# Hybrid layer: memory attention, mLSTM, forgetting attention, gated merge, output projection, FFN

A Trainium2 kernel in raw Bass, and a series of changes to it. Each change is traced through the code, then its result is given.

The SP queue streams weights in units of two K tiles into four `w_raw` slots; the scalar engine rounds each unit into `w_hi`, the remainder goes to `w_lo`, and the PE waits for `split_done` before using a unit. For every K tile the PE accumulates three products, high by high, high by low and low by high, into two of the four `acc` banks, and alternate jobs alternate between bank pairs. The vector engine empties each finished job in `finish_job` and counts it in `acc_read`, which lets the PE reuse the banks. The attention steps of the previous head group, and the transposes that turn finished tiles into operands, run at fixed units between the matmuls through the four `att` banks. Explicit semaphores with counts computed from unit, job and group numbers order the engines, and `link` orders vector instructions among themselves.

## The inputs

The reference program's inputs, by name, type and shape:

~~~text
x: float32 [1, 256, 2048]
mem: float32 [1, 256, 2048]
norm_mix: float32 [1, 2048]
w_in: float32 [1, 2048, 14352]
b_in: float32 [1, 14352]
conv_w: float32 [1, 4, 2048]
conv_b: float32 [1, 2048]
mlstm_norm: float32 [1, 1024]
norm_mem: float32 [1, 2048]
w_mem_kv: float32 [1, 2048, 2048]
w_br_fox: float32 [1, 1024, 2048]
w_br_mlstm: float32 [1, 1024, 2048]
w_br_mem: float32 [1, 1024, 2048]
w_out: float32 [1, 2048, 2048]
norm_ffn: float32 [1, 2048]
w_ffn_in: float32 [1, 2048, 11264]
w_ffn_out: float32 [1, 5632, 2048]
norm_final: float32 [2048]
~~~

## The kernel

This version passes the check below. Parts that the changes do not touch are left out, as marked.

~~~python
from contextlib import ExitStack
import concourse.bass as bass
from concourse import mybir
F32 = mybir.dt.float32
F32R = mybir.dt.float32r
ALU = mybir.AluOpType
ACT = mybir.ActivationFunctionType
AX_X = mybir.AxisListType.X
P = 128
SEQ = 256
TT = SEQ // P
D = 2048
KD = D // P
NCOL = 512
UK = 2
NT = D // NCOL
EPS = 1e-6
MEM_LEN = 256
FOX_H, FOX_D = 8, 128
ML_H, ML_D = 4, 256
MEM_H, MEM_D = 4, 256
W = 1024
KW = W // P
D_FF = -(-8 * D // (3 * 256)) * 256
FT = D_FF // NCOL
FT_A = (FT + 1) // 2
RING = 4
LEAD = RING - 1
GROUPS = 4
GC = W // GROUPS
FOX_Q, FOX_F = 0, 3 * W
ML_Q = FOX_F + FOX_H
ML_V = ML_Q + 2 * W
ML_I = ML_Q + 3 * W
ML_O = ML_I + 2 * ML_H
MEM_Q = ML_O + W
GATES = MEM_Q + W
SMALL = FOX_H + 2 * ML_H
class Job:
    def __init__(self, lhs, kts, width, loads=1):
        self.lhs, self.kts, self.width, self.loads = lhs, kts, width, loads
        self.units = kts // UK
class Phase:
    def __init__(self, name, jobs, iters):
        self.name, self.jobs, self.iters = name, jobs, iters
        self.units = [(j, k) for j, job in enumerate(jobs) for k in range(job.units)]
def phases():
    out = [
        Phase("mem", [Job("mem", KD, NCOL, 2), Job("u", KD, GC)], GROUPS),
        Phase("ml", [Job("u", KD, NCOL, 2), Job("u", KD, NCOL, 2)], GROUPS),
        Phase("fox", [Job("u", KD, NCOL, 2), Job("u", KD, GC)], GROUPS),
        Phase("merge", [Job("u", KD, NCOL, 2), Job("y_mem", KW, NCOL), Job("u", KD, NCOL),
                        Job("y_ml", KW, NCOL), Job("u", KD, NCOL), Job("y_fox", KW, NCOL)], NT),
        Phase("out", [Job("merged", KD, NCOL, 2)] + [Job("merged", KD, NCOL)] * (NT - 1), 1),
        Phase("ffn_a", [Job("u", KD, NCOL), Job("u", KD, NCOL)], FT_A),
        Phase("down_a", [Job("hidden", FT_A * NCOL // P, NCOL)] * NT, 1),
        Phase("ffn_b", [Job("u", KD, NCOL), Job("u", KD, NCOL)], FT - FT_A),
        Phase("down_b", [Job("hidden", (FT - FT_A) * NCOL // P, NCOL)] * NT, 1),
    ]
    unit = job = 0
    loads = [0] * RING
    for p in out:
        p.unit0, p.job0, p.loads0 = unit, job, list(loads)
        p.per_slot = [sum(p.jobs[j].loads for j, _ in p.units[s::RING]) for s in range(RING)]
        loads = [a + b * p.iters for a, b in zip(loads, p.per_slot)]
        unit += len(p.units) * p.iters
        job += len(p.jobs) * p.iters
        assert len(p.units) % RING == 0 and len(p.jobs) % 2 == 0
    for p, q in zip(out, out[1:]):
        assert p.iters == 1 or p.jobs[0].loads == q.jobs[0].loads
    return out, unit
PHASES, UNITS = phases()
PHASE = {p.name: p for p in PHASES}
LINKS = {"mem": 2, "ml": 8, "fox": 5, "merge": 6, "ffn_a": 0, "ffn_b": 0}
class Chain:
    def __init__(self, engine, sem, links):
        self.engine, self.sem, self.links, self.n, self.turn = engine, sem, links, 0, None
    def link(self, instruction):
        instruction.then_inc(self.sem, 1)
        self.n += 1
        value = self.n if self.turn is None else self.turn + self.n
        self.engine.wait_ge(self.sem, value)
    def enter(self, i, first, phase):
        self.per = self.links[phase]
        self.turn, self.at = (i - first) * self.per, self.n
    def leave(self, turns):
        assert self.n - self.at == self.per, (self.n - self.at, self.per)
        self.n, self.turn = self.at + self.per * turns, None
def peeled(i):
    return isinstance(i, int)
def run_phases(engine, iteration, chain=None):
# ... lines 92 to 100 left out
def hybrid_layer(nc, x, mem, norm_mix, w_in, b_in, conv_w, conv_b, mlstm_norm, norm_mem, w_mem_kv,
# ... lines 102 to 104 left out
    def at(name, shape, dt, offset):
        return nc.alloc_sbuf_tensor_at(name, shape, dt, offset=offset)
# ... lines 107 to 114 left out
    with ctx:
        def sem(name):
            return ctx.enter_context(nc.semaphore(name))
# ... lines 118 to 130 left out
        KB = 1024
# ... lines 132 to 179 left out
        V_MIX, V_MEM, V_FFN, V_CB, V_CW = 0, KD, 2 * KD, 3 * KD, 4 * KD
# ... lines 181 to 183 left out
        acc = ctx.enter_context(nc.psum_tensor("acc", [P, 4, NCOL], F32))
        att = ctx.enter_context(nc.psum_tensor("att", [P, 4, NCOL], F32))
        raw_full = [sem(f"raw_full{s}") for s in range(RING)]
        hi_done, split_done, unit_used = sem("hi_done"), sem("split_done"), sem("unit_used")
        acc_read = sem("acc_read")
        bias_full = [sem("bias_full0"), sem("bias_full1")]
        consts, vecs_in, vecs_turned, vecs_done = sem("consts"), sem("vecs_in"), sem("vecs_turned"), sem("vecs_done")
        mem_here, x_here, small_here, small_bias_here, res_here, final_here = (
            sem("mem_here"), sem("x_here"), sem("small_here"), sem("small_bias_here"), sem("res_here"), sem("final_here"))
        start_turned, start_hi, start_lo = sem("start_turned"), sem("start_hi"), sem("start_lo")
        squared, mean_sq, rooted, rstd_done = sem("squared"), sem("mean_sq"), sem("rooted"), sem("rstd_done")
        small_hi_done, small_split, small_mm, small_act, small_dve, small_pe = (
            sem("small_hi_done"), sem("small_split"), sem("small_mm"), sem("small_act"), sem("small_dve"),
            sem("small_pe"))
        step_pe = {b: sem(f"{b}_step_pe") for b in ("mem", "ml", "fox")}
        step_dve = {b: sem(f"{b}_step_dve") for b in ("mem", "ml", "fox")}
        step_act = {b: sem(f"{b}_step_act") for b in ("mem", "ml", "fox")}
        y_hi = {b: sem(f"{b}_y_hi") for b in ("mem", "ml", "fox")}
# ... lines 202 to 207 left out
        PE_STEPS = {"mem": 4, "ml": 4, "fox": 5}
        DVE_STEPS = {"mem": 4, "ml": 6, "fox": 5}
        ACT_STEPS = {"mem": 3, "ml": 7, "fox": 4}
        TILE0 = {"merge": 0, "out": NT, "ffn_a": 2 * NT, "ffn_b": 2 * NT + FT_A}
        def iteration_units(phase, i):
            for u, (j, k) in enumerate(phase.units):
                yield i * len(phase.units) + (phase.unit0 + u), u % RING, u, j, phase.jobs[j], k
        def job_number(phase, i, j):
            return i * len(phase.jobs) + (phase.job0 + j)
        def pair(w, first, step, i, rows):
            v = w[:, first:first + 2 * step].rearrange("(k p) (g c) -> p k g c", p=P, g=2)
            return v[:, rows, :, bass.ds(i * GC, GC)]
        def flat(w, cols, rows):
            return w.rearrange("(k p) c -> p k c", p=P)[:, rows, cols]
        def source(phase, i, j, k):
            rows = slice(k * UK, (k + 1) * UK)
            if phase.name == "mem":
                return pair(w_mem_kv[0], 0, W, i, rows) if j == 0 else \
                    flat(w_in[0], bass.ds(i * GC + MEM_Q, GC), rows)
            if phase.name == "ml":
                return pair(w_in[0], ML_Q, W, i, rows) if j == 0 else pair(w_in[0], ML_V, ML_O - ML_V, i, rows)
            if phase.name == "fox":
                return pair(w_in[0], FOX_Q, W, i, rows) if j == 0 else \
                    flat(w_in[0], bass.ds(i * GC + 2 * W, GC), rows)
            if phase.name == "merge":
                b = 2 - j // 2
                if j % 2 == 0:
                    return flat(w_in[0], bass.ds(i * NCOL + (GATES + b * D), NCOL), rows)
                return flat((w_br_fox, w_br_mlstm, w_br_mem)[b][0], bass.ds((i - 1) * NCOL + NCOL, NCOL), rows)
            if phase.name == "out":
                return flat(w_out[0], slice(j * NCOL, (j + 1) * NCOL), rows)
            tile0 = 0 if phase.name.endswith("a") else FT_A
            if phase.name.startswith("ffn"):
                return flat(w_ffn_in[0], bass.ds(i * NCOL + (tile0 * NCOL + j * D_FF), NCOL), rows)
            kt0 = tile0 * NCOL // P
            rows = slice(kt0 + k * UK, kt0 + (k + 1) * UK)
            return flat(w_ffn_out[0], slice(j * NCOL, (j + 1) * NCOL), rows)
        def bias_of(phase, j):
            if phase.name == "mem":
                return (1, 0, 1) if j == 1 else None
            if phase.name in ("ml", "fox"):
                return (j, 0, 1)
            if phase.name == "merge" and j % 2 == 0:
                return ((j // 2) % 2, j // 4, 2 - (j // 2) % 2)
            return None
        BIAS0 = {"mem": (0, 0), "ml": (0, GROUPS), "fox": (GROUPS, 2 * GROUPS), "merge": (2 * GROUPS, 3 * GROUPS)}
        def bias_number(phase, i, j):
            slot, k, per = bias_of(phase, j)
            return slot, i * per + (BIAS0[phase.name][slot] + k)
# ... lines 257 to 269 left out
        def _(sp):
            def iteration(phase, i, prev):
                for n, slot, u, j, job, k in iteration_units(phase, i):
                    if k == 0 and bias_of(phase, j):
                        bslot, number = bias_number(phase, i, j)
                        if not (peeled(i) and phase.unit0 == 0):
                            sp.wait_ge(acc_read, job_number(phase, i, j) - 1)
                        sp.dma_start(bias[:, bslot, 0:job.width] if job.width != NCOL or phase.name == "merge" else
                                     bias[:, bslot, :].rearrange("p (g c) -> p g c", g=2),
                                     bias_source(phase, i, j)).then_inc(bias_full[bslot], 16)
                    if not (peeled(i) and phase.unit0 == 0 and u < RING):
                        sp.wait_ge(split_done, n - (RING - 1))
                    src = source(phase, i, j, k)
                    if job.loads == 1:
                        sp.dma_start(w_raw[:, slot, :, 0:job.width], src).then_inc(raw_full[slot], 16)
                    else:
                        for g in range(2):
                            half = src[:, :, g, :] if len(src.shape) == 4 else src[:, :, g * GC:(g + 1) * GC]
                            sp.dma_start(w_raw[:, slot, :, g * GC:(g + 1) * GC], half).then_inc(raw_full[slot], 16)
                    if phase.name == "out" and u == 2 * LEAD:
                        sp.wait_ge(unit_used, PHASE["out"].unit0)
                        sp.dma_start(res[:], x[0].rearrange("(t p) c -> p t c", p=P)).then_inc(res_here, 16)
                        sp.dma_start(g_final[:], norm_final.partition_broadcast(P)).then_inc(final_here, 16)
            run_phases(sp, iteration)
            for n in range(NT):
                for t in range(TT):
                    sp.wait_ge(final_done, n * TT + t + 1)
                    sp.dma_start(out[0, t * P:(t + 1) * P, n * NCOL:(n + 1) * NCOL],
                                 res[:, t, n * NCOL:(n + 1) * NCOL]).then_inc(stored, 16)
            sp.wait_ge(stored, 16 * NT * TT)
        @block.gpsimd
        def _(pool):
# ... lines 302 to 318 left out
        def _(pe):
            def turn(dst, src):
                return pe.matmul(dst, src, ident[0:src.shape[0], 0:src.shape[0]], is_transpose=True)
            def start_group(g):
                if g == 0:
                    pe.wait_ge(mem_here, 16)
                if g == KD // 2:
                    pe.wait_ge(x_here, 16)
                if g >= 4:
                    pe.wait_ge(start_lo, g - 3)
                src = mem_in if g < KD // 2 else x_in
                for k in range(2):
                    kt = (2 * g + k) % KD
                    for t in range(TT):
                        last = turn(att[:, g % 4, k * SEQ + t * P:k * SEQ + (t + 1) * P],
                                    src[:, t, kt * P:(kt + 1) * P])
                last.then_inc(start_turned, 1)
# ... lines 336 to 355 left out
                    turn(att[:, 3, t * ML_H:(t + 1) * ML_H], a_ml[:, t * P:(t + 1) * P])
                for t in range(TT):
                    last = turn(att[:, 2, t * ML_H:(t + 1) * ML_H], fm_ml[:, t * P:(t + 1) * P])
                last.then_inc(small_pe, 1)
            def mem_turn_qk(a):
                pe.wait_ge(acc_read, a * 2 + (PHASE["mem"].job0 + 2))
                for d in range(2):
                    for t in range(TT):
                        turn(att[:, 0, d * SEQ + t * P:d * SEQ + (t + 1) * P], buf_b[:, t, 0, d * P:(d + 1) * P])
                        last = turn(att[:, 1, d * SEQ + t * P:d * SEQ + (t + 1) * P],
                                    buf_a[:, t, d * P:(d + 1) * P])
                last.then_inc(step_pe["mem"], 1)
            def mem_scores(a):
                pe.wait_ge(step_dve["mem"], a * DVE_STEPS["mem"] + 1)
                pe.wait_ge(step_act["mem"], a * ACT_STEPS["mem"] + 1)
# ... lines 371 to 375 left out
                last.then_inc(step_pe["mem"], 1)
            def mem_turn_p(a):
                pe.wait_ge(step_dve["mem"], a * DVE_STEPS["mem"] + 3)
                for m in range(2):
# ... lines 380 to 382 left out
                last.then_inc(step_pe["mem"], 1)
            def mem_values(a):
                pe.wait_ge(step_dve["mem"], a * DVE_STEPS["mem"] + 4)
                for e in range(2):
# ... lines 387 to 390 left out
                last.then_inc(step_pe["mem"], 1)
            def ml_turn_qk(a):
                pe.wait_ge(acc_read, a * 2 + (PHASE["ml"].job0 + 2))
                for g in range(4):
                    for t in range(TT):
                        last = turn(att[:, g // 2, (g % 2) * SEQ + t * P:(g % 2) * SEQ + (t + 1) * P],
                                    buf_a[:, t, g * P:(g + 1) * P])
                last.then_inc(step_pe["ml"], 1)
            def ml_scores(a):
                pe.wait_ge(step_dve["ml"], a * DVE_STEPS["ml"] + 2)
                for s, cols, ts in ((0, slice(0, SEQ), slice(0, SEQ)), (1, slice(SEQ, SEQ + P), slice(P, SEQ))):
                    for d in range(2):
                        pe.matmul(att[:, 2, cols], buf_t[:, 2 + d, s * P:(s + 1) * P], buf_t[:, d, ts],
                                  start=(d == 0), stop=(d == 1))
                last = pe.matmul(att[:, 3, 0:SEQ], plus_one[:], buf_f[0:ML_H, 0, :], start=True, stop=True)
                last.then_inc(step_pe["ml"], 1)
            def ml_values(a):
                pe.wait_ge(step_dve["ml"], a * DVE_STEPS["ml"] + 4)
                p_t = buf_p[:, 2:4, :].rearrange("p a b -> p (a b)")
# ... lines 410 to 413 left out
                last.then_inc(step_pe["ml"], 1)
            def ml_turn_y(a):
                pe.wait_ge(step_dve["ml"], a * DVE_STEPS["ml"] + 6)
                for e in range(2):
# ... lines 418 to 420 left out
                last.then_inc(step_pe["ml"], 1)
            def fox_turn_qk(a):
                pe.wait_ge(acc_read, a * 2 + (PHASE["fox"].job0 + 2))
                for h in range(2):
                    for g in range(2):
                        for t in range(TT):
                            last = turn(att[:, h, g * SEQ + t * P:g * SEQ + (t + 1) * P],
                                        buf_a[:, t, g * GC + h * P:g * GC + (h + 1) * P])
                last.then_inc(step_pe["fox"], 1)
            def fox_scores(a):
                pe.wait_ge(step_dve["fox"], a * DVE_STEPS["fox"] + 2)
                pe.wait_ge(step_act["fox"], a * ACT_STEPS["fox"] + 1)
                for h in range(2):
                    for t, cols, n in ((0, slice(0, P), P), (1, slice(P, P + SEQ), SEQ)):
                        pe.matmul(att[:, 2 + h, cols], buf_x[:, 2 * h, t * P:(t + 1) * P],
                                  buf_x[:, 2 * h + 1, 0:n], start=True, stop=False)
                        last = pe.matmul(att[:, 2 + h, cols], minus_one[:], buf_f[:, h, 0:n],
                                         start=False, stop=True)
                    last.then_inc(step_pe["fox"], 1)
            def fox_turn_p(a):
                pe.wait_ge(step_dve["fox"], a * DVE_STEPS["fox"] + 4)
                for h in range(2):
# ... lines 443 to 445 left out
                last.then_inc(step_pe["fox"], 1)
            def fox_values(a):
                pe.wait_ge(step_dve["fox"], a * DVE_STEPS["fox"] + 5)
                pe.wait_ge(step_act["fox"], a * ACT_STEPS["fox"] + 4)
                for h in range(2):
                    p_t = buf_t[:, 2 * h:2 * h + 2, :].rearrange("p a b -> p (a b)")
                    pe.matmul(att[:, 2, h * SEQ:(h + 1) * SEQ], buf_b[:, 0, 0, h * P:(h + 1) * P],
                              p_t[:, 0:SEQ], start=True, stop=False)
                    last = pe.matmul(att[:, 2, h * SEQ + P:(h + 1) * SEQ], buf_b[:, 1, 0, h * P:(h + 1) * P],
                                     p_t[:, SEQ:SEQ + P], start=False, stop=True)
                last.then_inc(step_pe["fox"], 1)
            def turn_tile(src, q, jobs):
                pe.wait_ge(acc_read, jobs)
                for b in range(2):
                    for k in range(2):
                        for t in range(TT):
                            last = turn(att[:, b, k * SEQ + t * P:k * SEQ + (t + 1) * P],
                                        src[:, t, (2 * b + k) * P:(2 * b + k + 1) * P])
                    last.then_inc(tile_turned, 1)
            def tile_split(q):
                pe.wait_ge(tile_lo, q * 2 + 2)
            def y_split(b):
                def wait(a):
                    pe.wait_ge(y_done[b], a + 1)
                return wait
            ATTENTION = {"mem": {0: mem_turn_qk, 2: mem_scores, 4: mem_turn_p, 6: mem_values, 9: y_split("mem")},
                         "ml": {0: ml_turn_qk, 5: ml_scores, 8: ml_values, 12: ml_turn_y, 15: y_split("ml")},
                         "fox": {0: fox_turn_qk, 3: fox_scores, 7: fox_turn_p, 10: fox_values, 13: y_split("fox")}}
            def after_unit(phase, i, prev, u):
                if prev is None:
                    if 4 + u < KD:
                        start_group(4 + u)
                elif prev.name in ATTENTION:
                    if u in ATTENTION[prev.name]:
                        ATTENTION[prev.name][u](GROUPS - 1 if peeled(i) else i - 1)
                if phase.name == "ml" and prev.name == "mem":
                    for at_unit, do in ((8, small_products), (10, small_turn), (12, small_back)):
                        if u == at_unit:
                            do()
                    if u == 15:
                        pe.wait_ge(small_dve, 4)
                        pe.wait_ge(small_act, 3)
                q = tile_turned_in(phase, i, prev, u, 1)
                if q is not None:
                    turn_tile(*q)
                q = tile_turned_in(phase, i, prev, u, 5)
                if q is not None:
                    tile_split(q[1])
            def tile_turned_in(phase, i, prev, u, place):
                jobs = job_number(phase, i, phase.units[u][0])
                j, k = phase.units[u]
                if k != place:
                    return None
                if phase.name == "merge" and prev is phase and j == 0:
                    return merged, i - 1, jobs
                if phase.name == "out":
                    if j == 0:
                        return merged, NT - 1, jobs
                    return res[:, :, (j - 1) * NCOL:j * NCOL], NT + j - 1, jobs
                if phase.name == "ffn_a" and prev.name == "out" and j == 0:
                    return res[:, :, (NT - 1) * NCOL:NT * NCOL], 2 * NT - 1, jobs
                if phase.name in ("ffn_a", "ffn_b") and prev is phase and j == 0:
                    return buf_a, i + (TILE0[phase.name] - 1), jobs
                if phase.name in ("down_a", "down_b") and j == 0:
                    return buf_a, TILE0["ffn_a"] + (FT_A if phase.name == "down_a" else FT) - 1, jobs
                return None
            def ready_operand(phase, i, prev, j, k):
                if prev is None:
                    pe.wait_ge(start_lo, (KD // UK) * j + k + 1)
                if phase.name == "merge" and prev.name == "fox" and j == 5 and k == 0:
                    pe.wait_ge(y_done["fox"], GROUPS)
                if phase.name == "merge" and prev.name == "fox" and j == 1 and k == 0:
                    pe.wait_ge(y_done["mem"], GROUPS)
                    pe.wait_ge(y_done["ml"], GROUPS)
                per_tile = NCOL // P // UK
                if phase.name == "out" and j == 0 and k in (0, (NT - 1) * per_tile):
                    pe.wait_ge(tile_lo, 2 * (NT - 1 if k == 0 else NT))
                if phase.name == "ffn_a" and prev.name == "out" and j == 0 and k in (0, (NT - 1) * per_tile):
                    pe.wait_ge(tile_lo, 2 * (2 * NT - 1 if k == 0 else 2 * NT))
                if phase.name in ("down_a", "down_b") and j == 0:
                    tiles = phase.jobs[0].kts * P // NCOL
                    done = TILE0["ffn_a"] + (FT_A if phase.name == "down_a" else FT)
                    if k in (0, (tiles - 1) * per_tile):
                        pe.wait_ge(tile_lo, 2 * (done - 1 if k == 0 else done))
            def iteration(phase, i, prev):
                for n, slot, u, j, job, k in iteration_units(phase, i):
                    if k == 0 and prev is not None:
                        pe.wait_ge(acc_read, job_number(phase, i, j) - 1)
                    ready_operand(phase, i, prev, j, k)
                    pe.wait_ge(split_done, n + 1)
                    hi, lo = lhs[job.lhs]
                    for kk in range(UK):
                        kt = k * UK + kk
                        for t in range(TT):
                            for a, b in ((hi, w_hi), (hi, w_lo), (lo, w_hi)):
                                last = pe.matmul(acc[:, 2 * (j % 2) + t, 0:job.width],
                                                 a[:, kt, t * P:(t + 1) * P], b[:, slot, kk, 0:job.width],
                                                 start=(kt == 0 and a is hi and b is w_hi),
                                                 stop=(kt == job.kts - 1 and a is lo))
                    last.then_inc(unit_used, 1)
                    after_unit(phase, i, prev, u)
            pe.wait_ge(consts, 1)
            pe.wait_ge(vecs_in, 96)
            turn(att[:, 3, 0:P], vec_rows[:])
            turn(att[:, 3, P:P + KW], ml_rows[:]).then_inc(vecs_turned, 1)
            for g in range(3):
                start_group(g)
            pe.wait_ge(vecs_done, 1)
            start_group(3)
            run_phases(pe, iteration)
        @block.scalar
        def _(act):
            def round_unit(n, slot, number, width, first):
                act.wait_ge(raw_full[slot], number * 16)
                if not first:
                    act.wait_ge(unit_used, n - (RING - 1))
                act.activation(w_hi[:, slot, :, 0:width], w_raw[:, slot, :, 0:width], ACT.Copy).then_inc(hi_done, 1)
            def start_group(g):
                act.wait_ge(start_turned, g + 1)
                hi = mem_hi if g < KD // 2 else u_hi
                for k in range(2):
                    kt = (2 * g + k) % KD
                    gain = (V_MEM if g < KD // 2 else V_MIX) + kt
                    last = act.activation(hi[:, kt, :], att[:, g % 4, k * SEQ:(k + 1) * SEQ], ACT.Copy,
                                          scale=vec[:, gain:gain + 1])
                last.then_inc(start_hi, 1)
# ... lines 572 to 581 left out
            def small_round():
                act.wait_ge(small_here, 32)
                act.activation(small_hi[:], small_raw[:], ACT.Copy).then_inc(small_hi_done, 1)
            def small_log():
# ... lines 586 to 670 left out
            def square_tile(which, n, ready):
                act.wait_ge(ready[0], ready[1])
                for t in range(TT):
                    act.activation(scratch[:], res[:, t, n * NCOL:(n + 1) * NCOL], ACT.Square,
                                   accum_out=ssq[:, which, t, n:n + 1]).then_inc(squared, 1)
                    if not (n == NT - 1 and t == TT - 1 and which == 3):
                        act.wait_ge(squared, (which * TT if which < 2 else 2 * TT + (which - 2) * TT * NT) + n * TT + t + 1)
            ATTENTION = {"mem": {0: mem_k, 2: mem_exp, 6: mem_y},
                         "ml": {0: ml_pad, 2: ml_sigmoids, 5: ml_exp, 9: ml_square, 12: ml_y},
                         "fox": {0: fox_qk, 3: fox_exp, 7: fox_p, 10: fox_y}}
            def after_unit(phase, i, prev, u, n):
                last_of_job = u + 1 == len(phase.units) or phase.units[u + 1][1] == 0
                if prev is None:
                    if 4 + u < KD:
                        start_group(4 + u)
                    if u == 5:
                        square_start(0)
                    if u == 6:
                        root(0)
                    if u == 12:
                        square_start(1)
                    if u == 13:
                        root(1)
                elif prev.name in ATTENTION:
                    if u in ATTENTION[prev.name]:
                        ATTENTION[prev.name][u](GROUPS - 1 if peeled(i) else i - 1)
                if phase.name == "ml" and prev.name == "mem":
                    for at_unit, do in ((6, small_round), (9, small_log), (12, small_floor)):
                        if u == at_unit:
                            do()
                if phase.name == "merge":
                    if u == 1 and prev.name == "merge":
                        tile_hi_part(merged_hi, (i - 1) * 4, i - 1)
                    if last_of_job and phase.units[u][0] % 2 == 0:
                        j = phase.units[u][0] // 2
                        act.wait_ge(acc_read, job_number(phase, i, 2 * j) + 1)
                        act.activation(gate[:], gate[:], ACT.Sigmoid).then_inc(gate_done, 1)
                if phase.name == "out":
                    j = u // (KD // UK)
                    if u % (KD // UK) == 1:
                        if j == 0:
                            tile_hi_part(merged_hi, (NT - 1) * 4, NT - 1)
                        else:
                            tile_hi_part(u_hi, (j - 1) * 4, NT + j - 1, V_FFN)
                    if last_of_job:
                        square_tile(2, j, (acc_read, job_number(phase, i, j) + 1))
                if phase.name in ("ffn_a", "ffn_b"):
                    if u == 1:
                        if prev.name == "out":
                            tile_hi_part(u_hi, (NT - 1) * 4, 2 * NT - 1, V_FFN)
                        elif prev is phase:
                            tile_hi_part(h_hi, (i - 1) * 4, i + (TILE0[phase.name] - 1))
                    if prev.name == "out" and u == 3:
                        root(2)
                    if last_of_job and phase.units[u][0] == 0:
                        act.wait_ge(unit_used, n + 1)
                        act.wait_ge(rstd_done, 3)
                        for t in range(TT):
                            act.activation(gate[:, t, :], acc[:, t, :], ACT.Sigmoid,
                                           scale=rstd[:, 2, t:t + 1]).then_inc(ffn_sig, 1)
                if phase.name in ("down_a", "down_b"):
                    if u == 1:
                        tiles = FT_A if phase.name == "down_a" else FT - FT_A
                        q = TILE0["ffn_a"] + (FT_A if phase.name == "down_a" else FT) - 1
                        tile_hi_part(h_hi, (tiles - 1) * 4, q)
                    if last_of_job and phase.name == "down_b":
                        j = phase.units[u][0]
                        square_tile(3, j, (acc_read, job_number(phase, i, j) + 1))
# ... lines 739 to 757 left out
            def iteration(phase, i, prev):
                for n, slot, u, j, job, k in iteration_units(phase, i):
                    ahead(phase, i, u)
                    after_unit(phase, i, prev, u, n)
            act.dma_start(mem_in[:], mem[0].rearrange("(t p) c -> p t c", p=P)).then_inc(mem_here, 16)
            rows = lambda v: v.rearrange("(r c) -> r c", c=P)
            act.dma_start(ml_rows[:], rows(mlstm_norm[0])).then_inc(vecs_in, 16)
            for r0, v in ((V_MIX, norm_mix[0]), (V_MEM, norm_mem[0]), (V_FFN, norm_ffn[0]), (V_CB, conv_b[0])):
                act.dma_start(vec_rows[r0:r0 + KD, :], rows(v)).then_inc(vecs_in, 16)
            act.dma_start(vec_rows[V_CW:V_CW + 4 * KD, :],
                          conv_w[0].rearrange("j (r c) -> (j r) c", c=P)).then_inc(vecs_in, 16)
            act.dma_start(x_in[:], x[0].rearrange("(t p) c -> p t c", p=P)).then_inc(x_here, 16)
            small_w = w_in[0].rearrange("(k p) c -> p k c", p=P)
            act.dma_start(small_raw[:, :, 0:FOX_H], small_w[:, :, FOX_F:FOX_F + FOX_H]).then_inc(small_here, 16)
            act.dma_start(small_raw[:, :, FOX_H:SMALL], small_w[:, :, ML_I:ML_I + 2 * ML_H]).then_inc(small_here, 16)
            act.dma_start(small_bias[:, 0:FOX_H], b_in[0, FOX_F:FOX_F + FOX_H].partition_broadcast(P)
                          ).then_inc(small_bias_here, 16)
            act.dma_start(small_bias[:, FOX_H:SMALL], b_in[0, ML_I:ML_I + 2 * ML_H].partition_broadcast(P)
                          ).then_inc(small_bias_here, 16)
            for u in range(LEAD):
                round_unit(u, u, PHASES[0].jobs[0].loads, NCOL, True)
            act.wait_ge(vecs_done, 1)
            for g in range(4):
                start_group(g)
            run_phases(act, iteration)
            root(3)
        @block.vector
        def _(dve):
# ... lines 786 to 791 left out
            def start_group(g):
                dve.wait_ge(start_hi, g + 1)
                hi, lo = (mem_hi, mem_lo) if g < KD // 2 else (u_hi, u_lo)
                for k in range(2):
                    kt = (2 * g + k) % KD
                    gain = (V_MEM if g < KD // 2 else V_MIX) + kt
                    last = dve.scalar_tensor_tensor(lo[:, kt, :], att[:, g % 4, k * SEQ:(k + 1) * SEQ],
                                                    vec[:, gain:gain + 1], hi[:, kt, :].bitcast(F32),
                                                    ALU.mult, ALU.subtract)
                last.then_inc(start_lo, 1)
# ... lines 802 to 814 left out
            def small_remainder():
                dve.wait_ge(small_hi_done, 1)
                dve.tensor_tensor(small_lo[:], small_raw[:], small_hi[:].bitcast(F32), ALU.subtract
                                  ).then_inc(small_split, 1)
            def small_logits():
                dve.wait_ge(small_mm, 1)
                dve.wait_ge(small_bias_here, 32)
                for t in range(TT):
                    last = dve.scalar_tensor_tensor(z[:, t, :], att[:, 3, t * SMALL:(t + 1) * SMALL],
                                                    rstd[:, 1, t:t + 1], small_bias[:], ALU.mult, ALU.add)
                link(last)
                dve.scalar_tensor_tensor(z_abs[:], z[:], -1.0, z[:], ALU.mult, ALU.max).then_inc(small_dve, 1)
            def small_log_sigmoid():
# ... lines 828 to 842 left out
            def y_lo(b, a):
                dve.wait_ge(y_hi[b], a + 1)
                bank = 1 if b == "mem" else 2
                dve.tensor_tensor(y[b][1][:, bass.ds(a * 2, 2), :], att[:, bank, :].rearrange("p (e t) -> p e t", e=2),
                                  y[b][0][:, bass.ds(a * 2, 2), :].bitcast(F32), ALU.subtract
                                  ).then_inc(y_done[b], 1)
            def mem_q(a):
                dve.wait_ge(step_pe["mem"], a * 4 + 1)
# ... lines 851 to 867 left out
            def mem_y(a):
                y_lo("mem", a)
# ... lines 870 to 925 left out
            def ml_y(a):
                dve.wait_ge(y_hi["ml"], a + 1)
                for e in range(2):
                    last = dve.scalar_tensor_tensor(
# ... lines 930 to 932 left out
                        ALU.mult, ALU.subtract)
                last.then_inc(y_done["ml"], 1)
            def fox_qk(a):
                for h in range(2):
# ... lines 937 to 965 left out
            def fox_y(a):
                y_lo("fox", a)
            def tile_lo_part(hi, lo, kt0, q, gain=None):
                for b in range(2):
# ... lines 970 to 974 left out
                    else:
                        for k in range(2):
                            kt = kt0 + 2 * b + k
                            last = dve.scalar_tensor_tensor(lo[:, kt, :], att[:, b, k * SEQ:(k + 1) * SEQ],
                                                            vec[:, gain + kt:gain + kt + 1],
                                                            hi[:, kt, :].bitcast(F32), ALU.mult, ALU.subtract)
                    last.then_inc(tile_lo, 1)
            ATTENTION = {"mem": {0: mem_q, 2: mem_max, 4: mem_p, 6: mem_y},
                         "ml": {0: ml_conv_1, 1: ml_conv_2, 3: ml_silu, 5: ml_weights, 8: ml_denominator,
                                9: ml_output, 12: ml_y},
                         "fox": {0: fox_qk, 3: fox_max, 7: fox_p, 10: fox_y}}
            def finish_job(phase, i, prev, j, n):
                job = phase.jobs[j]
                bank = 2 * (j % 2)
                number = job_number(phase, i, j)
                dve.wait_ge(unit_used, n + 1)
                if not (peeled(i) and phase.job0 == 0 and j == 0):
                    dve.wait_ge(acc_read, number)
                b = bias_of(phase, j)
                if b:
                    slot, load = bias_number(phase, i, j)
                    dve.wait_ge(bias_full[slot], load * 16 + 16)
                if phase.name in ATTENTION:
                    if prev is not None:
                        a = GROUPS - 1 if peeled(i) else i - 1
                        steps = {"mem": (4, 1), "ml": (1, 3), "fox": (1, 5)}[prev.name][j]
                        dve.wait_ge(step_pe[prev.name], a * PE_STEPS[prev.name] + steps)
# ... lines 1002 to 1017 left out
                elif phase.name == "merge":
# ... lines 1019 to 1021 left out
                    for t in range(TT):
                        if j == 1:
                            last = dve.tensor_tensor(merged[:, t, :], acc[:, bank + t, :], gate[:, t, :], ALU.mult)
                        else:
                            link(dve.tensor_tensor(scratch[:], acc[:, bank + t, :], gate[:, t, :], ALU.mult))
                            last = dve.tensor_tensor(merged[:, t, :], merged[:, t, :], scratch[:], ALU.add)
                            if t + 1 < TT:
                                link(last)
                elif phase.name in ("out", "down_a", "down_b"):
                    if phase.name == "out" and j == 0:
                        dve.wait_ge(res_here, 16)
                    cols = slice(j * NCOL, (j + 1) * NCOL)
                    for t in range(TT):
                        last = dve.tensor_tensor(res[:, t, cols], acc[:, bank + t, :], res[:, t, cols], ALU.add)
                elif j == 0:
                    tiles = 0 if phase.name == "ffn_a" else FT_A
                    for t in range(TT):
                        dve.wait_ge(ffn_sig, i * TT + (tiles * TT + t + 1))
                        last = dve.scalar_tensor_tensor(merged[:, t, :], acc[:, bank + t, :], rstd[:, 2, t:t + 1],
                                                        gate[:, t, :], ALU.mult, ALU.mult)
                else:
                    dve.wait_ge(tile_turned, i * 2 + 2 * TILE0[phase.name])
                    for t in range(TT):
                        last = dve.scalar_tensor_tensor(buf_a[:, t, :], acc[:, bank + t, :], rstd[:, 2, t:t + 1],
                                                        merged[:, t, :], ALU.mult, ALU.mult)
                last.then_inc(acc_read, 1)
            def after_unit(phase, i, prev, u, n):
                if prev is None and u == 7:
                    invert(0)
                if prev is None and u == 15:
                    invert(1)
                if u + 1 == len(phase.units) or phase.units[u + 1][1] == 0:
                    finish_job(phase, i, prev, phase.units[u][0], n)
                if prev is None:
                    if 4 + u < KD:
                        start_group(4 + u)
                    if u == 6:
                        mean_square(0, TT, 1)
                    if u == 13:
                        mean_square(1, 2 * TT, 1)
                elif prev.name in ATTENTION and u in ATTENTION[prev.name]:
                    ATTENTION[prev.name][u](GROUPS - 1 if peeled(i) else i - 1)
                if phase.name == "ml" and prev.name == "mem":
                    for at_unit, do in ((7, small_remainder), (9, small_logits), (10, small_log_sigmoid),
                                        (11, small_scans), (12, small_columns)):
                        if u == at_unit:
                            do()
                    if u == 12:
                        dve.memset(buf_x[:, :, 0:3], 0.0)
                if phase.name == "merge" and prev is phase and u == 1:
                    tile_lo_part(merged_hi, merged_lo, (i - 1) * 4, i - 1)
                if phase.name == "out" and u % (KD // UK) == 1:
                    j = u // (KD // UK)
                    if j == 0:
                        tile_lo_part(merged_hi, merged_lo, (NT - 1) * 4, NT - 1)
                    else:
                        tile_lo_part(u_hi, u_lo, (j - 1) * 4, NT + j - 1, V_FFN)
                if phase.name in ("ffn_a", "ffn_b") and u == 1:
                    if prev.name == "out":
                        tile_lo_part(u_hi, u_lo, (NT - 1) * 4, 2 * NT - 1, V_FFN)
                        mean_square(2, 2 * TT + TT * NT, NT)
                    elif prev is phase:
                        tile_lo_part(h_hi, h_lo, (i - 1) * 4, i + (TILE0[phase.name] - 1))
                if phase.name == "ffn_a" and prev.name == "out" and u == 4:
                    invert(2)
                if phase.name in ("down_a", "down_b") and u == 1:
                    tiles = FT_A if phase.name == "down_a" else FT - FT_A
                    q = TILE0["ffn_a"] + (FT_A if phase.name == "down_a" else FT) - 1
                    tile_lo_part(h_hi, h_lo, (tiles - 1) * 4, q)
# ... lines 1091 to 1111 left out
            invert(3)
            dve.wait_ge(final_here, 16)
            for n in range(NT):
                cols = slice(n * NCOL, (n + 1) * NCOL)
# ... lines 1116 to 1118 left out
def kernel(x, mem, norm_mix, w_in, b_in, conv_w, conv_b, mlstm_norm, norm_mem, w_mem_kv, w_br_fox,
# ... lines 1120 to 1130 left out
    for name, value in given.items():
        a = np.ascontiguousarray(value)
        arrays["in_" + name] = a
        args[name] = nc.dram_tensor("in_" + name, a.shape, mb.dt.from_np(a.dtype), kind="ExternalInput").ap()
    out = nc.dram_tensor("out_y", (1, SEQ, D), mb.dt.float32, kind="ExternalOutput").ap()
# ... lines 1136 to 1138 left out
~~~

## The check

Each version is built for the chip and then run in the instruction-level simulator with its race detector on. The run must end, and the outputs must be finite and agree with the reference within bounds. A version can fail by a data race (a PSUM bank conflict among them), a semaphore race, a deadlock, NaN or inf, wrong values, a read of memory that it has not written, or a refusal by the build. The simulator fills memory that was never written with NaN and refuses most reads of bytes that still belong to an earlier tile.

## Change 1, to the kernel above

~~~diff
--- before.py
+++ after.py
@@ -71,7 +71,7 @@
     return out, unit
 PHASES, UNITS = phases()
 PHASE = {p.name: p for p in PHASES}
-LINKS = {"mem": 2, "ml": 8, "fox": 5, "merge": 6, "ffn_a": 0, "ffn_b": 0}
+LINKS = {"mem": 2, "ml": 8, "fox": 5, "merge": 4, "ffn_a": 0, "ffn_b": 0}
 class Chain:
     def __init__(self, engine, sem, links):
         self.engine, self.sem, self.links, self.n, self.turn = engine, sem, links, 0, None
@@ -188,8 +188,8 @@
         acc_read = sem("acc_read")
         bias_full = [sem("bias_full0"), sem("bias_full1")]
         consts, vecs_in, vecs_turned, vecs_done = sem("consts"), sem("vecs_in"), sem("vecs_turned"), sem("vecs_done")
-        mem_here, x_here, small_here, small_bias_here, res_here, final_here = (
-            sem("mem_here"), sem("x_here"), sem("small_here"), sem("small_bias_here"), sem("res_here"), sem("final_here"))
+        mem_here, x_here, small_here, res_here, final_here = (
+            sem("mem_here"), sem("x_here"), sem("small_here"), sem("res_here"), sem("final_here"))
         start_turned, start_hi, start_lo = sem("start_turned"), sem("start_hi"), sem("start_lo")
         squared, mean_sq, rooted, rstd_done = sem("squared"), sem("mean_sq"), sem("rooted"), sem("rstd_done")
         small_hi_done, small_split, small_mm, small_act, small_dve, small_pe = (
@@ -233,7 +233,7 @@
                 b = 2 - j // 2
                 if j % 2 == 0:
                     return flat(w_in[0], bass.ds(i * NCOL + (GATES + b * D), NCOL), rows)
-                return flat((w_br_fox, w_br_mlstm, w_br_mem)[b][0], bass.ds((i - 1) * NCOL + NCOL, NCOL), rows)
+                return flat((w_br_fox, w_br_mlstm, w_br_mem)[b][0], bass.ds(i * NCOL, NCOL), rows)
             if phase.name == "out":
                 return flat(w_out[0], slice(j * NCOL, (j + 1) * NCOL), rows)
             tile0 = 0 if phase.name.endswith("a") else FT_A
@@ -277,6 +277,8 @@
                         sp.dma_start(bias[:, bslot, 0:job.width] if job.width != NCOL or phase.name == "merge" else
                                      bias[:, bslot, :].rearrange("p (g c) -> p g c", g=2),
                                      bias_source(phase, i, j)).then_inc(bias_full[bslot], 16)
+                    if phase.name == "merge" and j == 1 and k == 0:
+                        sp.wait_ge(mem_here, 16)
                     if not (peeled(i) and phase.unit0 == 0 and u < RING):
                         sp.wait_ge(split_done, n - (RING - 1))
                     src = source(phase, i, j, k)
@@ -359,6 +361,7 @@
                 last.then_inc(small_pe, 1)
             def mem_turn_qk(a):
                 pe.wait_ge(acc_read, a * 2 + (PHASE["mem"].job0 + 2))
+                pe.wait_ge(y_done["mem"], a * 1)
                 for d in range(2):
                     for t in range(TT):
                         turn(att[:, 0, d * SEQ + t * P:d * SEQ + (t + 1) * P], buf_b[:, t, 0, d * P:(d + 1) * P])
@@ -456,6 +459,7 @@
                 last.then_inc(step_pe["fox"], 1)
             def turn_tile(src, q, jobs):
                 pe.wait_ge(acc_read, jobs)
+                pe.wait_ge(tile_lo, q * 2)
                 for b in range(2):
                     for k in range(2):
                         for t in range(TT):
@@ -545,7 +549,7 @@
                     last.then_inc(unit_used, 1)
                     after_unit(phase, i, prev, u)
             pe.wait_ge(consts, 1)
-            pe.wait_ge(vecs_in, 96)
+            pe.wait_ge(vecs_in, 32)
             turn(att[:, 3, 0:P], vec_rows[:])
             turn(att[:, 3, P:P + KW], ml_rows[:]).then_inc(vecs_turned, 1)
             for g in range(3):
@@ -771,11 +775,11 @@
             act.dma_start(small_raw[:, :, 0:FOX_H], small_w[:, :, FOX_F:FOX_F + FOX_H]).then_inc(small_here, 16)
             act.dma_start(small_raw[:, :, FOX_H:SMALL], small_w[:, :, ML_I:ML_I + 2 * ML_H]).then_inc(small_here, 16)
             act.dma_start(small_bias[:, 0:FOX_H], b_in[0, FOX_F:FOX_F + FOX_H].partition_broadcast(P)
-                          ).then_inc(small_bias_here, 16)
+                          ).then_inc(small_here, 16)
             act.dma_start(small_bias[:, FOX_H:SMALL], b_in[0, ML_I:ML_I + 2 * ML_H].partition_broadcast(P)
-                          ).then_inc(small_bias_here, 16)
+                          ).then_inc(small_here, 16)
             for u in range(LEAD):
-                round_unit(u, u, PHASES[0].jobs[0].loads, NCOL, True)
+                round_unit(u, u, 1, NCOL, True)
             act.wait_ge(vecs_done, 1)
             for g in range(4):
                 start_group(g)
@@ -818,7 +822,7 @@
                                   ).then_inc(small_split, 1)
             def small_logits():
                 dve.wait_ge(small_mm, 1)
-                dve.wait_ge(small_bias_here, 32)
+                dve.wait_ge(small_here, 64)
                 for t in range(TT):
                     last = dve.scalar_tensor_tensor(z[:, t, :], att[:, 3, t * SMALL:(t + 1) * SMALL],
                                                     rstd[:, 1, t:t + 1], small_bias[:], ALU.mult, ALU.add)
@@ -988,8 +992,6 @@
                 bank = 2 * (j % 2)
                 number = job_number(phase, i, j)
                 dve.wait_ge(unit_used, n + 1)
-                if not (peeled(i) and phase.job0 == 0 and j == 0):
-                    dve.wait_ge(acc_read, number)
                 b = bias_of(phase, j)
                 if b:
                     slot, load = bias_number(phase, i, j)
@@ -1025,8 +1027,6 @@
                         else:
                             link(dve.tensor_tensor(scratch[:], acc[:, bank + t, :], gate[:, t, :], ALU.mult))
                             last = dve.tensor_tensor(merged[:, t, :], merged[:, t, :], scratch[:], ALU.add)
-                            if t + 1 < TT:
-                                link(last)
                 elif phase.name in ("out", "down_a", "down_b"):
                     if phase.name == "out" and j == 0:
                         dve.wait_ge(res_here, 16)
@@ -1041,6 +1041,7 @@
                                                         gate[:, t, :], ALU.mult, ALU.mult)
                 else:
                     dve.wait_ge(tile_turned, i * 2 + 2 * TILE0[phase.name])
+                    dve.wait_ge(acc_read, number)
                     for t in range(TT):
                         last = dve.scalar_tensor_tensor(buf_a[:, t, :], acc[:, bank + t, :], rstd[:, 2, t:t + 1],
                                                         merged[:, t, :], ALU.mult, ALU.mult)
~~~

The change rewrites several waits and start-up counts, merges small_bias_here into small_here, drops acc_read waits and a merge link in finish_job, and simplifies a merge weight offset. Two things are to be checked: whether vec_rows and ml_rows have fully landed when vecs_in reaches 32, and whether both halves of a w_raw slot have landed when round_unit's first calls read it.

The scalar queue issues six loads on `vecs_in`: `ml_rows`, four vectors of `KD` = 16 rows into `vec_rows`, and `conv_w` with 64 rows. Each adds 16, so the full count is 96. `pe.wait_ge(vecs_in, 32)` passes after two loads' worth. Even two complete loads cover at most 64 + 16 = 80 of the 128 rows, and `turn(att[:, 3, 0:P], vec_rows[:])` reads all 128. At least 48 rows are ordered by nothing. A row that has not landed still holds the NaN fill and becomes a NaN column of `att`.

A slot of the first job is filled by two loads, 32 on `raw_full[slot]`. `round_unit(u, u, 1, NCOL, True)` waits for 16 and reads both halves, so this place is broken too. It stands on the scalar queue behind all twelve `dma_start` calls, while the PE's turn needs only two of them.

The `small_here` wait for 32, now with four loads behind it, and the lost `scratch` link belong to later phases. The first turn already puts NaN into `att`.

Verdict: it produces NaN or inf.

Result: the version produced NaN or inf.

~~~text
NonfiniteError: att has 12288 nan elements, 75%
~~~

## Change 2, to the kernel above

~~~diff
--- before.py
+++ after.py
@@ -359,6 +359,7 @@
                 last.then_inc(small_pe, 1)
             def mem_turn_qk(a):
                 pe.wait_ge(acc_read, a * 2 + (PHASE["mem"].job0 + 2))
+                pe.wait_ge(y_done["mem"], a * 1)
                 for d in range(2):
                     for t in range(TT):
                         turn(att[:, 0, d * SEQ + t * P:d * SEQ + (t + 1) * P], buf_b[:, t, 0, d * P:(d + 1) * P])
@@ -398,6 +399,7 @@
                 last.then_inc(step_pe["ml"], 1)
             def ml_scores(a):
                 pe.wait_ge(step_dve["ml"], a * DVE_STEPS["ml"] + 2)
+                pe.wait_ge(y_done["ml"], a * 1)
                 for s, cols, ts in ((0, slice(0, SEQ), slice(0, SEQ)), (1, slice(SEQ, SEQ + P), slice(P, SEQ))):
                     for d in range(2):
                         pe.matmul(att[:, 2, cols], buf_t[:, 2 + d, s * P:(s + 1) * P], buf_t[:, d, ts],
@@ -430,6 +432,7 @@
             def fox_scores(a):
                 pe.wait_ge(step_dve["fox"], a * DVE_STEPS["fox"] + 2)
                 pe.wait_ge(step_act["fox"], a * ACT_STEPS["fox"] + 1)
+                pe.wait_ge(y_done["fox"], a * 1)
                 for h in range(2):
                     for t, cols, n in ((0, slice(0, P), P), (1, slice(P, P + SEQ), SEQ)):
                         pe.matmul(att[:, 2 + h, cols], buf_x[:, 2 * h, t * P:(t + 1) * P],
@@ -456,21 +459,16 @@
                 last.then_inc(step_pe["fox"], 1)
             def turn_tile(src, q, jobs):
                 pe.wait_ge(acc_read, jobs)
+                pe.wait_ge(tile_lo, q * 2)
                 for b in range(2):
                     for k in range(2):
                         for t in range(TT):
                             last = turn(att[:, b, k * SEQ + t * P:k * SEQ + (t + 1) * P],
                                         src[:, t, (2 * b + k) * P:(2 * b + k + 1) * P])
                     last.then_inc(tile_turned, 1)
-            def tile_split(q):
-                pe.wait_ge(tile_lo, q * 2 + 2)
-            def y_split(b):
-                def wait(a):
-                    pe.wait_ge(y_done[b], a + 1)
-                return wait
-            ATTENTION = {"mem": {0: mem_turn_qk, 2: mem_scores, 4: mem_turn_p, 6: mem_values, 9: y_split("mem")},
-                         "ml": {0: ml_turn_qk, 5: ml_scores, 8: ml_values, 12: ml_turn_y, 15: y_split("ml")},
-                         "fox": {0: fox_turn_qk, 3: fox_scores, 7: fox_turn_p, 10: fox_values, 13: y_split("fox")}}
+            ATTENTION = {"mem": {0: mem_turn_qk, 2: mem_scores, 4: mem_turn_p, 6: mem_values},
+                         "ml": {0: ml_turn_qk, 5: ml_scores, 8: ml_values, 12: ml_turn_y},
+                         "fox": {0: fox_turn_qk, 3: fox_scores, 7: fox_turn_p, 10: fox_values}}
             def after_unit(phase, i, prev, u):
                 if prev is None:
                     if 4 + u < KD:
@@ -483,32 +481,29 @@
                         if u == at_unit:
                             do()
                     if u == 15:
+                        pe.wait_ge(y_done["mem"], GROUPS)
                         pe.wait_ge(small_dve, 4)
                         pe.wait_ge(small_act, 3)
-                q = tile_turned_in(phase, i, prev, u, 1)
-                if q is not None:
-                    turn_tile(*q)
-                q = tile_turned_in(phase, i, prev, u, 5)
-                if q is not None:
-                    tile_split(q[1])
-            def tile_turned_in(phase, i, prev, u, place):
-                jobs = job_number(phase, i, phase.units[u][0])
-                j, k = phase.units[u]
-                if k != place:
-                    return None
-                if phase.name == "merge" and prev is phase and j == 0:
-                    return merged, i - 1, jobs
-                if phase.name == "out":
+                if phase.name == "fox" and prev.name == "ml" and u == 15:
+                    pe.wait_ge(y_done["ml"], GROUPS)
+                if phase.name == "merge" and prev.name == "merge" and u == 1:
+                    turn_tile(merged, i - 1, job_number(phase, i, 0))
+                if phase.name == "out" and u % (KD // UK) == 1:
+                    j = u // (KD // UK)
                     if j == 0:
-                        return merged, NT - 1, jobs
-                    return res[:, :, (j - 1) * NCOL:j * NCOL], NT + j - 1, jobs
-                if phase.name == "ffn_a" and prev.name == "out" and j == 0:
-                    return res[:, :, (NT - 1) * NCOL:NT * NCOL], 2 * NT - 1, jobs
-                if phase.name in ("ffn_a", "ffn_b") and prev is phase and j == 0:
-                    return buf_a, i + (TILE0[phase.name] - 1), jobs
-                if phase.name in ("down_a", "down_b") and j == 0:
-                    return buf_a, TILE0["ffn_a"] + (FT_A if phase.name == "down_a" else FT) - 1, jobs
-                return None
+                        turn_tile(merged, NT - 1, job_number(phase, i, 0))
+                    else:
+                        turn_tile(res[:, :, (j - 1) * NCOL:j * NCOL], NT + j - 1, job_number(phase, i, j))
+                if phase.name == "ffn_a" and u == 1:
+                    if prev.name == "out":
+                        turn_tile(res[:, :, (NT - 1) * NCOL:NT * NCOL], 2 * NT - 1, job_number(phase, i, 0))
+                    else:
+                        turn_tile(buf_a, i + (TILE0["ffn_a"] - 1), job_number(phase, i, 0))
+                if phase.name == "ffn_b" and u == 1 and prev.name == "ffn_b":
+                    turn_tile(buf_a, i + (TILE0["ffn_b"] - 1), job_number(phase, i, 0))
+                if phase.name in ("down_a", "down_b") and u == 1:
+                    turn_tile(buf_a, TILE0["ffn_b"] - 1 if phase.name == "down_a" else TILE0["ffn_b"] + FT - FT_A - 1,
+                              job_number(phase, i, 0))
             def ready_operand(phase, i, prev, j, k):
                 if prev is None:
                     pe.wait_ge(start_lo, (KD // UK) * j + k + 1)
@@ -771,11 +766,11 @@
             act.dma_start(small_raw[:, :, 0:FOX_H], small_w[:, :, FOX_F:FOX_F + FOX_H]).then_inc(small_here, 16)
             act.dma_start(small_raw[:, :, FOX_H:SMALL], small_w[:, :, ML_I:ML_I + 2 * ML_H]).then_inc(small_here, 16)
             act.dma_start(small_bias[:, 0:FOX_H], b_in[0, FOX_F:FOX_F + FOX_H].partition_broadcast(P)
-                          ).then_inc(small_bias_here, 16)
+                          ).then_inc(small_here, 16)
             act.dma_start(small_bias[:, FOX_H:SMALL], b_in[0, ML_I:ML_I + 2 * ML_H].partition_broadcast(P)
-                          ).then_inc(small_bias_here, 16)
+                          ).then_inc(small_here, 16)
             for u in range(LEAD):
-                round_unit(u, u, PHASES[0].jobs[0].loads, NCOL, True)
+                round_unit(u, u, 1, NCOL, True)
             act.wait_ge(vecs_done, 1)
             for g in range(4):
                 start_group(g)
~~~

The change replaces the PE's later split waits with waits before the next writes to att, inlines tile_turned_in, and alters the start-up increments and counts. Two things are to be checked: whether both halves of a w_raw slot have landed when round_unit's first calls read it, and whether small_bias_here reaches the 32 that small_logits waits for.

The first job is `Job("mem", KD, NCOL, 2)`, so the SP fills each of its units with two loads, columns 0 to 255 and 256 to 511. Each adds 16 to `raw_full[slot]`, and a full slot counts 32. `round_unit(u, u, 1, NCOL, True)` makes `act.wait_ge(raw_full[slot], number * 16)` ask for 16, and the activation then reads columns 0 to 511. The Trainium skill's DMA page says that two DMAs in flight on one semaphore can fill each other's count, and that only the full count shows the data has landed. Sixteen may come from either load or from parts of both, so at slot 0 neither half is ordered before the read.

Both `small_bias` loads now increment `small_here`. Nothing raises `small_bias_here` any more; it stays at 0, and `small_logits` would wait for 32 without end. `small_round`'s wait for 32 on `small_here` also has four possible sources.

Those two waits sit at units 9 and 6 of the first `ml` iteration. The `round_unit` calls come before `run_phases`, so the semaphore race on `raw_full[0]` is met first.

Verdict: it fails with a semaphore race.

Result: the version failed with a semaphore race.

~~~text
SemaphoreRace: Activation (I-7399) waits for semaphore $100 raw_full0 >= 16, which can be met by SP (I-113) (incremented it to 16) and also by SP (I-114) (incremented it to 32): on hardware the wait may pass after either.
~~~

## Change 3, to the kernel above

~~~diff
--- before.py
+++ after.py
@@ -462,15 +462,9 @@
                             last = turn(att[:, b, k * SEQ + t * P:k * SEQ + (t + 1) * P],
                                         src[:, t, (2 * b + k) * P:(2 * b + k + 1) * P])
                     last.then_inc(tile_turned, 1)
-            def tile_split(q):
-                pe.wait_ge(tile_lo, q * 2 + 2)
-            def y_split(b):
-                def wait(a):
-                    pe.wait_ge(y_done[b], a + 1)
-                return wait
-            ATTENTION = {"mem": {0: mem_turn_qk, 2: mem_scores, 4: mem_turn_p, 6: mem_values, 9: y_split("mem")},
-                         "ml": {0: ml_turn_qk, 5: ml_scores, 8: ml_values, 12: ml_turn_y, 15: y_split("ml")},
-                         "fox": {0: fox_turn_qk, 3: fox_scores, 7: fox_turn_p, 10: fox_values, 13: y_split("fox")}}
+            ATTENTION = {"mem": {0: mem_turn_qk, 2: mem_scores, 4: mem_turn_p, 6: mem_values},
+                         "ml": {0: ml_turn_qk, 5: ml_scores, 8: ml_values, 12: ml_turn_y},
+                         "fox": {0: fox_turn_qk, 3: fox_scores, 7: fox_turn_p, 10: fox_values}}
             def after_unit(phase, i, prev, u):
                 if prev is None:
                     if 4 + u < KD:
@@ -483,32 +477,29 @@
                         if u == at_unit:
                             do()
                     if u == 15:
+                        pe.wait_ge(y_done["mem"], GROUPS)
                         pe.wait_ge(small_dve, 4)
                         pe.wait_ge(small_act, 3)
-                q = tile_turned_in(phase, i, prev, u, 1)
-                if q is not None:
-                    turn_tile(*q)
-                q = tile_turned_in(phase, i, prev, u, 5)
-                if q is not None:
-                    tile_split(q[1])
-            def tile_turned_in(phase, i, prev, u, place):
-                jobs = job_number(phase, i, phase.units[u][0])
-                j, k = phase.units[u]
-                if k != place:
-                    return None
-                if phase.name == "merge" and prev is phase and j == 0:
-                    return merged, i - 1, jobs
-                if phase.name == "out":
+                if phase.name == "fox" and prev.name == "ml" and u == 15:
+                    pe.wait_ge(y_done["ml"], GROUPS)
+                if phase.name == "merge" and prev.name == "merge" and u == 1:
+                    turn_tile(merged, i - 1, job_number(phase, i, 0))
+                if phase.name == "out" and u % (KD // UK) == 1:
+                    j = u // (KD // UK)
                     if j == 0:
-                        return merged, NT - 1, jobs
-                    return res[:, :, (j - 1) * NCOL:j * NCOL], NT + j - 1, jobs
-                if phase.name == "ffn_a" and prev.name == "out" and j == 0:
-                    return res[:, :, (NT - 1) * NCOL:NT * NCOL], 2 * NT - 1, jobs
-                if phase.name in ("ffn_a", "ffn_b") and prev is phase and j == 0:
-                    return buf_a, i + (TILE0[phase.name] - 1), jobs
-                if phase.name in ("down_a", "down_b") and j == 0:
-                    return buf_a, TILE0["ffn_a"] + (FT_A if phase.name == "down_a" else FT) - 1, jobs
-                return None
+                        turn_tile(merged, NT - 1, job_number(phase, i, 0))
+                    else:
+                        turn_tile(res[:, :, (j - 1) * NCOL:j * NCOL], NT + j - 1, job_number(phase, i, j))
+                if phase.name == "ffn_a" and u == 1:
+                    if prev.name == "out":
+                        turn_tile(res[:, :, (NT - 1) * NCOL:NT * NCOL], 2 * NT - 1, job_number(phase, i, 0))
+                    else:
+                        turn_tile(buf_a, i + (TILE0["ffn_a"] - 1), job_number(phase, i, 0))
+                if phase.name == "ffn_b" and u == 1 and prev.name == "ffn_b":
+                    turn_tile(buf_a, i + (TILE0["ffn_b"] - 1), job_number(phase, i, 0))
+                if phase.name in ("down_a", "down_b") and u == 1:
+                    turn_tile(buf_a, TILE0["ffn_b"] - 1 if phase.name == "down_a" else TILE0["ffn_b"] + FT - FT_A - 1,
+                              job_number(phase, i, 0))
             def ready_operand(phase, i, prev, j, k):
                 if prev is None:
                     pe.wait_ge(start_lo, (KD // UK) * j + k + 1)
~~~

The change removes tile_split and y_split from the PE, inlines tile_turned_in into after_unit, and adds y_done waits near the ends of the mem and ml turns. Two things are to be checked: whether tile_lo_part has finished reading att banks 0 and 1 before turn_tile rewrites them, and whether y_lo and ml_y have finished reading their att bank before the next group's PE step rewrites it.

`turn_tile` begins with `pe.wait_ge(acc_read, jobs)`, and only `finish_job` raises `acc_read`. In `merge`, the vector engine splits tile i-1 at `u == 1` of iteration i and then finishes jobs at units 7, 11, 19, 23, 31 and 35; the next turn waits for all six. In `out`, the split at unit 8(j-1)+1 precedes job j-1's finish at 8(j-1)+7, which the turn in job j awaits. Between successive turns in the `ffn` and `down` phases whole jobs are likewise finished and counted. The Trainium skill's PSUM page calls the vector queue strict FIFO and has an attached increment fire when its instruction completes, so banks 0 and 1 are read before the rewrite.

`mem_y`, `ml_y` and `fox_y` handle group i-1 at units 6, 12 and 10 of iteration i; job 1 finishes at unit 15. The next group's first PE step waits for `acc_read` at 2i + `job0` + 2, which is that job's increment.

For the last groups, `y_done` at `GROUPS` = 4 is awaited at unit 15 of the first `ml` and `fox` iterations, and before job 5 of the first `merge` iteration. The small steps before that `ml` unit write banks 2 and 3 in the lines printed, while `y_lo` reads bank 1 for mem. These rewrites follow their reads.

Verdict: it passes the check.

Result: the version passed the check.

## Change 4, on top of change 3

~~~diff
--- before.py
+++ after.py
@@ -71,7 +71,7 @@
     return out, unit
 PHASES, UNITS = phases()
 PHASE = {p.name: p for p in PHASES}
-LINKS = {"mem": 2, "ml": 8, "fox": 5, "merge": 6, "ffn_a": 0, "ffn_b": 0}
+LINKS = {"mem": 2, "ml": 8, "fox": 5, "merge": 4, "ffn_a": 0, "ffn_b": 0}
 class Chain:
     def __init__(self, engine, sem, links):
         self.engine, self.sem, self.links, self.n, self.turn = engine, sem, links, 0, None
@@ -359,6 +359,7 @@
                 last.then_inc(small_pe, 1)
             def mem_turn_qk(a):
                 pe.wait_ge(acc_read, a * 2 + (PHASE["mem"].job0 + 2))
+                pe.wait_ge(y_done["mem"], a * 1)
                 for d in range(2):
                     for t in range(TT):
                         turn(att[:, 0, d * SEQ + t * P:d * SEQ + (t + 1) * P], buf_b[:, t, 0, d * P:(d + 1) * P])
@@ -398,6 +399,7 @@
                 last.then_inc(step_pe["ml"], 1)
             def ml_scores(a):
                 pe.wait_ge(step_dve["ml"], a * DVE_STEPS["ml"] + 2)
+                pe.wait_ge(y_done["ml"], a * 1)
                 for s, cols, ts in ((0, slice(0, SEQ), slice(0, SEQ)), (1, slice(SEQ, SEQ + P), slice(P, SEQ))):
                     for d in range(2):
                         pe.matmul(att[:, 2, cols], buf_t[:, 2 + d, s * P:(s + 1) * P], buf_t[:, d, ts],
@@ -430,6 +432,7 @@
             def fox_scores(a):
                 pe.wait_ge(step_dve["fox"], a * DVE_STEPS["fox"] + 2)
                 pe.wait_ge(step_act["fox"], a * ACT_STEPS["fox"] + 1)
+                pe.wait_ge(y_done["fox"], a * 1)
                 for h in range(2):
                     for t, cols, n in ((0, slice(0, P), P), (1, slice(P, P + SEQ), SEQ)):
                         pe.matmul(att[:, 2 + h, cols], buf_x[:, 2 * h, t * P:(t + 1) * P],
@@ -456,6 +459,7 @@
                 last.then_inc(step_pe["fox"], 1)
             def turn_tile(src, q, jobs):
                 pe.wait_ge(acc_read, jobs)
+                pe.wait_ge(tile_lo, q * 2)
                 for b in range(2):
                     for k in range(2):
                         for t in range(TT):
@@ -979,8 +983,6 @@
                 bank = 2 * (j % 2)
                 number = job_number(phase, i, j)
                 dve.wait_ge(unit_used, n + 1)
-                if not (peeled(i) and phase.job0 == 0 and j == 0):
-                    dve.wait_ge(acc_read, number)
                 b = bias_of(phase, j)
                 if b:
                     slot, load = bias_number(phase, i, j)
@@ -1016,8 +1018,6 @@
                         else:
                             link(dve.tensor_tensor(scratch[:], acc[:, bank + t, :], gate[:, t, :], ALU.mult))
                             last = dve.tensor_tensor(merged[:, t, :], merged[:, t, :], scratch[:], ALU.add)
-                            if t + 1 < TT:
-                                link(last)
                 elif phase.name in ("out", "down_a", "down_b"):
                     if phase.name == "out" and j == 0:
                         dve.wait_ge(res_here, 16)
@@ -1032,6 +1032,7 @@
                                                         gate[:, t, :], ALU.mult, ALU.mult)
                 else:
                     dve.wait_ge(tile_turned, i * 2 + 2 * TILE0[phase.name])
+                    dve.wait_ge(acc_read, number)
                     for t in range(TT):
                         last = dve.scalar_tensor_tensor(buf_a[:, t, :], acc[:, bank + t, :], rstd[:, 2, t:t + 1],
                                                         merged[:, t, :], ALU.mult, ALU.mult)
~~~

The change adds y_done and tile_lo waits on the PE, moves finish_job's acc_read wait into the second ffn job alone, and drops one merge link, with LINKS lowered to 4. Two things are to be checked: whether the first half's add has finished reading scratch before the second half's product overwrites it, and whether each merge add reads merged after the previous job's write has completed.

Merge jobs 3 and 5 each issue on the vector queue: product t = 0 into `scratch`, `link`, add t = 0, product t = 1 into `scratch`, `link`, add t = 1. With `link(last)` deleted, add t = 0 carries no increment, since `last.then_inc(acc_read, 1)` reaches only add t = 1. Product t = 1 is issued with no wait on that add. `LINKS` at 4 matches two jobs of two products, so the assertion in `leave` holds, but the write to `scratch` is ordered only behind the first product, not behind the add that reads it. The queue's order alone is not enough for the race detector, which demands a wait or an explicit drain between these two vector instructions.

`merge` has `job0` = 24. In its first iteration job 1 brings `acc_read` to 26. For job 3 the PE waits for `job_number(phase, i, j) - 1` = 26 and then raises `unit_used`, on which `finish_job` waits. Job 5 takes the same path with 28, job 3's increment. The reads of `merged` are ordered.

The second half's overwrite of `scratch` is a data race.

Verdict: it fails with a data race.

Result: the version failed with a data race.

~~~text
RaceCondition: Single-core race (core 0)
WRITE(scratch_81) without proper synchronization with prior op READ(scratch_81) which is DVE instruction #569, but this WRITE is only synchronized with DVE instructions through #568.
Prior Instruction I-10322 : DVE TensorTensor wait:S[dve_order]>=65 out=[dt.float32@merged_80_set:[[1024, 128], [1, 512]]] in=[dt.float32@merged_80_set:[[1024, 128], [1, 512]], dt.float32@scratch_81_set:[[512, 128], [1, 512]]] op=AluOpType.add 
Current Instruction I-10323 : DVE TensorTensor out=[dt.float32@scratch_81_set:[[512, 128], [1, 512]]] in=[dt.float32@acc_set+1536:[[2048, 128], [1, 512]], dt.float32@gate_79_set+512:[[1024, 128], [1, 512]]] op=AluOpType.mult  update:S[dve_order]++1
~~~
